# Overlap of the Fourier stage's drains with its matmuls in phase A, bank assignment of the sequence transform, and later waits at the entry to the mLSTM loop

A Trainium2 kernel in raw Bass, reviewed for correctness before it was run.

## The reference

~~~python
import jax, jax.numpy as jnp
from jax import lax
import numpy as np
D_MODEL = 2048
BATCH = 1
SEQ = 512
DEPTH = 1
MLSTM_HEADS = 4
MLSTM_HEAD_DIM = 256
D_MLSTM = MLSTM_HEADS * MLSTM_HEAD_DIM
CHUNK = 128
FOURIER_GROUPS = 4
FOURIER_GROUP_DIM = 256
D_FOURIER = FOURIER_GROUPS * FOURIER_GROUP_DIM
N_BRANCHES = 2
N_EXPERTS = 16
CAPACITY_FACTOR = 2
D_EXPERT = 1024
EPS = 1e-6
N_GATE_COLS = 4 * MLSTM_HEADS
N_IN = 4 * D_MLSTM + D_FOURIER + N_GATE_COLS + N_BRANCHES * D_MODEL
kernel_name = "hybrid_mlstm_fnet_ec_moe_encoder"
def rms_norm(x, g):
    xf = x.astype(jnp.float32)
    y = xf * lax.rsqrt(jnp.mean(xf * xf, axis=-1, keepdims=True) + EPS)
    return (y * g.astype(jnp.float32)).astype(x.dtype)
def _mlstm_scan(q, k, v, log_i, log_f):
    bsz, seq, nh, dh = q.shape
    nc = seq // CHUNK
    def chunks(a):
        a = a.reshape((bsz, nc, CHUNK) + a.shape[2:])
        return jnp.moveaxis(a, (1, 3), (0, 2))
    tril = jnp.tril(jnp.ones((CHUNK, CHUNK), dtype=bool))
    def step(carry, inp):
        c_st, n_st, m_st = carry
        qc, kc, vc, lic, lfc = inp
        b = jnp.cumsum(lfc, axis=-1)
        dmat = b[..., :, None] - b[..., None, :] + lic[..., None, :]
        dmat = jnp.where(tril, dmat, -jnp.inf)
        inter = b + m_st[..., None]
        m_j = jnp.maximum(inter, jnp.max(dmat, axis=-1))
        w = jnp.exp(dmat - m_j[..., None])
        s = jnp.einsum('bhjd,bhsd->bhjs', qc, kc) * w
        sc_inter = jnp.exp(inter - m_j)
        num = jnp.einsum('bhjs,bhse->bhje', s, vc) + sc_inter[..., None] * jnp.einsum('bhed,bhjd->bhje', c_st, qc)
        den = jnp.sum(s, axis=-1) + sc_inter * jnp.einsum('bhd,bhjd->bhj', n_st, qc)
        h = num / jnp.maximum(jnp.abs(den), jnp.exp(-m_j))[..., None]
        b_last = b[..., -1]
        g = b_last[..., None] - b + lic
        m_new = jnp.maximum(b_last + m_st, jnp.max(g, axis=-1))
        wk = jnp.exp(g - m_new[..., None])
        decay = jnp.exp(b_last + m_st - m_new)
        c_new = decay[..., None, None] * c_st + jnp.einsum('bhs,bhse,bhsd->bhed', wk, vc, kc)
        n_new = decay[..., None] * n_st + jnp.einsum('bhs,bhsd->bhd', wk, kc)
        return (c_new, n_new, m_new), h
    init = (jnp.zeros((bsz, nh, dh, dh), jnp.float32),
            jnp.zeros((bsz, nh, dh), jnp.float32),
            jnp.zeros((bsz, nh), jnp.float32))
    _, hs = lax.scan(step, init, (chunks(q), chunks(k), chunks(v), chunks(log_i), chunks(log_f)))
    hs = jnp.moveaxis(hs, (0, 2), (1, 3))
    return hs.reshape(bsz, seq, nh, dh)
def _mixer_block(h, w_in, b_if, mh_g, w_a, w_b, w_out):
    bsz, seq, _ = h.shape
    proj = jnp.einsum('bsd,dn->bsn', h, w_in)
    offs = np.cumsum([D_MLSTM, D_MLSTM, D_MLSTM, D_MLSTM, D_FOURIER, N_GATE_COLS])
    q, k, v, o_pre, u, if_pre, gate_pre = jnp.split(proj, offs, axis=-1)
    shp = (bsz, seq, MLSTM_HEADS, MLSTM_HEAD_DIM)
    qf = q.astype(jnp.float32).reshape(shp) * (MLSTM_HEAD_DIM ** -0.5)
    kf = k.astype(jnp.float32).reshape(shp)
    vf = v.astype(jnp.float32).reshape(shp)
    gates = if_pre.astype(jnp.float32).reshape(bsz, seq, 4, MLSTM_HEADS) + b_if.astype(jnp.float32)
    li_f, lf_f = gates[:, :, 0], jax.nn.log_sigmoid(gates[:, :, 1])
    li_b, lf_b = gates[:, :, 2], jax.nn.log_sigmoid(gates[:, :, 3])
    h_fwd = _mlstm_scan(qf, kf, vf, li_f, lf_f)
    flip = lambda a: jnp.flip(a, axis=1)
    h_bwd = flip(_mlstm_scan(flip(qf), flip(kf), flip(vf), flip(li_b), flip(lf_b)))
    hm = h_fwd + h_bwd
    hm = hm * lax.rsqrt(jnp.mean(hm * hm, axis=-1, keepdims=True) + EPS)
    hm = hm.reshape(bsz, seq, D_MLSTM) * mh_g.astype(jnp.float32)
    hm = (jax.nn.sigmoid(o_pre.astype(jnp.float32)) * hm).astype(h.dtype)
    y_a = jnp.einsum('bsc,cd->bsd', hm, w_a)
    ug = u.astype(jnp.float32).reshape(bsz, seq, FOURIER_GROUPS, FOURIER_GROUP_DIM)
    uf = jnp.fft.fft2(ug, axes=(1, 3), norm='ortho').real.astype(h.dtype)
    y_b = jnp.einsum('bsc,cd->bsd', uf.reshape(bsz, seq, D_FOURIER), w_b)
    g_a, g_b = jnp.split(jax.nn.sigmoid(gate_pre.astype(jnp.float32)), N_BRANCHES, axis=-1)
    merged = (g_a * y_a.astype(jnp.float32) + g_b * y_b.astype(jnp.float32)).astype(h.dtype)
    return jnp.einsum('bsd,de->bse', merged, w_out)
def _expert_choice_ffn(h, w_router, w1, w3, w2):
    bsz, seq, d = h.shape
    cap = CAPACITY_FACTOR * seq // N_EXPERTS
    logits = jnp.einsum('bsd,de->bse', h, w_router).astype(jnp.float32)
    aff = jax.nn.softmax(logits, axis=-1)
    gate, idx = lax.top_k(jnp.swapaxes(aff, 1, 2), cap)
    xg = jax.vmap(lambda hb, ib: hb[ib])(h, idx)
    a = jnp.einsum('becd,edf->becf', xg, w1)
    b = jnp.einsum('becd,edf->becf', xg, w3)
    y = jnp.einsum('becf,efd->becd', jax.nn.silu(a) * b, w2)
    y = y * gate[..., None].astype(y.dtype)
    out = jax.vmap(lambda ib, yb: jnp.zeros((seq, d), yb.dtype).at[ib.reshape(-1)].add(yb.reshape(-1, d)))(idx, y)
    return out
def setup_inputs(seed: int = 0) -> dict:
    key = jax.random.key(seed)
    ks = jax.random.split(key, 16)
    f32 = jnp.float32
    nrm = lambda k, shape, fan_in: jax.random.normal(k, shape, f32) * (fan_in ** -0.5)
    x = jax.random.normal(ks[0], (BATCH, SEQ, D_MODEL), f32)
    norm1_g = 1.0 + 0.02 * jax.random.normal(ks[1], (DEPTH, D_MODEL), f32)
    w_in = nrm(ks[2], (DEPTH, D_MODEL, N_IN), D_MODEL)
    b_i = 0.1 * jax.random.normal(ks[3], (DEPTH, 2, MLSTM_HEADS), f32)
    b_f = 3.0 + 3.0 * jax.random.uniform(ks[4], (DEPTH, 2, MLSTM_HEADS), f32)
    b_if = jnp.stack([b_i[:, 0], b_f[:, 0], b_i[:, 1], b_f[:, 1]], axis=1)
    mh_g = 1.0 + 0.02 * jax.random.normal(ks[5], (DEPTH, D_MLSTM), f32)
    w_a = nrm(ks[6], (DEPTH, D_MLSTM, D_MODEL), D_MLSTM)
    w_b = nrm(ks[7], (DEPTH, D_FOURIER, D_MODEL), D_FOURIER)
    w_out = nrm(ks[8], (DEPTH, D_MODEL, D_MODEL), D_MODEL)
    norm2_g = 1.0 + 0.02 * jax.random.normal(ks[9], (DEPTH, D_MODEL), f32)
    w_router = nrm(ks[10], (DEPTH, D_MODEL, N_EXPERTS), D_MODEL)
    w1 = nrm(ks[11], (DEPTH, N_EXPERTS, D_MODEL, D_EXPERT), D_MODEL)
    w3 = nrm(ks[12], (DEPTH, N_EXPERTS, D_MODEL, D_EXPERT), D_MODEL)
    w2 = nrm(ks[13], (DEPTH, N_EXPERTS, D_EXPERT, D_MODEL), D_EXPERT)
    final_g = 1.0 + 0.02 * jax.random.normal(ks[14], (D_MODEL,), f32)
    return {"x": x, "norm1_g": norm1_g, "w_in": w_in, "b_if": b_if, "mh_g": mh_g,
            "w_a": w_a, "w_b": w_b, "w_out": w_out, "norm2_g": norm2_g,
            "w_router": w_router, "w1": w1, "w3": w3, "w2": w2, "final_g": final_g}
def reference(x, norm1_g, w_in, b_if, mh_g, w_a, w_b, w_out, norm2_g, w_router, w1, w3, w2, final_g):
    for l in range(DEPTH):
        h = rms_norm(x, norm1_g[l])
        x = x + _mixer_block(h, w_in[l], b_if[l], mh_g[l], w_a[l], w_b[l], w_out[l])
        h2 = rms_norm(x, norm2_g[l])
        x = x + _expert_choice_ffn(h2, w_router[l], w1[l], w3[l], w2[l])
    return rms_norm(x, final_g)
_drawn_inputs = setup_inputs
def setup_inputs(seed=0):
    import zlib
    import numpy as np
    out = dict(_drawn_inputs(seed))
    spreads = {}
    factors = {'mh_g': 7.095, 'norm2_g': 4.323, 'final_g': 2.786}
    for name, (base, spread) in spreads.items():
        noise = np.random.default_rng([zlib.crc32(name.encode()), seed]).standard_normal(out[name].shape)
        drawn = base * np.exp(spread * noise) if base else spread * noise
        out[name] = __import__('jax').numpy.asarray(drawn.astype(out[name].dtype))
    for name, factor in factors.items():
        out[name] = (out[name] * factor).astype(out[name].dtype)
    return out
~~~

## The kernel before

This version passed the check below.

Parts that the change does not touch are left out, as marked.

~~~python
from contextlib import ExitStack
import numpy as np
import concourse.bass as bass
from concourse import mybir
ACT = mybir.ActivationFunctionType
ALU = mybir.AluOpType
F32 = mybir.dt.float32
F32R = mybir.dt.float32r
BF16 = mybir.dt.bfloat16
AXX = mybir.AxisListType.X
ds = bass.ds
P = 128
SEQ, D = 512, 2048
NT, KD = SEQ // P, D // P
H, DH = 4, 256
DM = H * DH
KM = DM // P
N_GATE = 4 * H
E, CAP, FE = 16, 64, 1024
KF = FE // P
EPS = 1e-6
NB = 512
COL_Q, COL_K, COL_V, COL_O, COL_U = (DM * i for i in range(5))
COL_IF = 5 * DM
COL_GA = COL_IF + N_GATE
COL_GB = COL_GA + D
MASKED = -1e30
DENSE_RING, DENSE_AHEAD = 4, 3
C_ID, C_IOTA, C_PAIR, C_SELI, C_SELF, C_MASK, C_SELROW = 0, 128, 256, 320, 384, 448, 1472
C_END = C_SELROW + 8 * P
def shape_constants():
# ... lines 32 to 43 left out
    c[:, C_MASK:C_MASK + NB] = np.tile(later, (1, NT))
    c[:, C_MASK + NB:C_MASK + 2 * NB] = np.tile(later.T, (1, NT))
# ... lines 46 to 50 left out
def build(nc, x, norm1_g, w_in, b_if, mh_g, w_a, w_b, w_out, norm2_g, w_router, w1, w3, w2, final_g,
# ... lines 52 to 54 left out
    KB = 1024
    BASE = 16512
    def sb(name, kb, shape, dt=F32):
        return nc.alloc_sbuf_tensor_at(name, shape, dt, offset=BASE + int(kb * KB))
    def sem(name):
        return ctx.enter_context(nc.semaphore(name))
# ... lines 61 to 76 left out
    xin = sb("xin", 140, [P, NT, D])
    vh = sb("vh", 140, [P, NT, 2, NB], F32R)
    vl = sb("vl", 156, [P, NT, 2, NB], F32R)
    uf = sb("uf", 172, [P, KM, NB])
    q_t = sb("q_t", 108, [P, 4, NB])
    k_t = sb("k_t", 116, [P, 4, NB])
# ... lines 83 to 139 left out
    ps = ctx.enter_context(nc.psum_tensor("ps", [P, 8, NB], F32))
# ... lines 141 to 160 left out
    A_N, C_N, D_N, E_N = 12, 32, 12, 16
    A_IT, C_IT, D_IT, E_IT = 2, 2, 4, 2
    A0 = 0
    C0 = A0 + A_N * A_IT
    D0 = C0 + C_N * C_IT
    D2 = D0 + D_N * D_IT
    E0 = D2 + D_N * D_IT
    DENSE = E0 + E_N * E_IT
# ... lines 169 to 176 left out
    dft_hi_ready, dft_lo_ready = sem("dft_hi_ready"), sem("dft_lo_ready")
    uh_ready, ul_ready = sem("uh_ready"), sem("ul_ready")
    v_mm, vh_ready, vl_ready = sem("v_mm"), sem("vh_ready"), sem("vl_ready")
    uf_act, uf_dve = sem("uf_act"), sem("uf_dve")
    gates_mm, g16_ready, gsel_mm = sem("gates_mm"), sem("g16_ready"), sem("gsel_mm")
    rows_dve, rows_act, rows_t = sem("rows_dve"), sem("rows_act"), sem("rows_t")
    cols_ready, wif_hi_ready, wif_lo_ready = sem("cols_ready"), sem("wif_hi_ready"), sem("wif_lo_ready")
    mh_scaled, negm_hi_ready, negm_lo_ready = sem("mh_scaled"), sem("negm_hi_ready"), sem("negm_lo_ready")
    kq_act, kq_dve, v_act, v_dve, o_tanh = (sem("kq_act"), sem("kq_dve"), sem("v_act"), sem("v_dve"),
                                             sem("o_tanh"))
    sel_ready, ones_ready = sem("sel_ready"), sem("ones_ready")
    bc_mm, diag_ready, wgt_ready, sc_mm, p_ready = (sem("bc_mm"), sem("diag_ready"), sem("wgt_ready"),
                                                    sem("sc_mm"), sem("p_ready"))
# ... lines 190 to 223 left out
    E_CH = 24
    RING, E_HI = len(eraw), 3
    @block.sync
    def _(sp):
# ... lines 228 to 236 left out
        sp.dma_start(cst[:, C_MASK:C_END], consts[:, C_MASK:C_END]).then_inc(tables_in, 16)
        for i in range(A_IT):
            for j in range(4 if i == 0 else 0, 8):
                load(A0 + i * A_N, 0, 0, j, row_chunk(w_in, 2 * j, COL_U, i))
# ... lines 241 to 288 left out
    def _(act):
        copy = ACT.Copy
        def split_hi(n0, per, i, j):
            n = n0 + j
            act.wait_ge(raw_in[n % DENSE_RING], i * (per // DENSE_RING * 16) + 16 * (n // DENSE_RING + 1))
            if n >= DENSE_RING:
                act.wait_ge(chunk_used, i * per + (n - DENSE_RING + 1))
            act.activation(hi[:, n % DENSE_RING], raw[:, n % DENSE_RING], copy).then_inc(hi_ready, 1)
        for t in range(NT):
            act.dma_start(xin[:, t], x[t * P:(t + 1) * P, :]).then_inc(x_in[t], 16)
        act.dma_start(g1_col, norm1_g.rearrange("o (k p) -> p (o k)", p=P)).then_inc(vectors_in, 16)
        act.dma_start(g2_col, norm2_g.rearrange("o (k p) -> p (o k)", p=P)).then_inc(vectors_in, 16)
        act.dma_start(mh_col, mh_g.rearrange("o (k p) -> p (o k)", p=P)).then_inc(vectors_in, 16)
        act.dma_start(bif_col, b_if.rearrange("o a (h c) -> (o a h) c", c=1)).then_inc(vectors_in, 16)
        act.dma_start(wif[:], w_in[:, COL_IF:COL_IF + N_GATE].rearrange("(k p) n -> p k n", p=P)).then_inc(vectors_in, 16)
        act.dma_start(dft_raw[:], dft_channel.rearrange("(k p) n -> p k n", p=P)).then_inc(dft_in, 16)
        for t in range(NT):
            act.wait_ge(x_in[t], 16)
            if t:
                act.wait_ge(ss1_ready, t)
            act.activation(junk[:], xin[:, t], ACT.Square, accum_out=ss1[:, t:t + 1]).then_inc(ss1_ready, 1)
        act.wait_ge(vectors_in, 16 * 5)
        for k in range(KD):
            act.wait_ge(xt_mm, k + 1)
            act.activation(xh[:, k], ps[:, k % 8], copy, scale=g1_col[:, k:k + 1]).then_inc(xh_ready, 1)
            if k >= KD - DENSE_AHEAD - 1 and k < KD - 1:
                split_hi(A0, 0, 0, k - (KD - DENSE_AHEAD - 1))
        act.wait_ge(dft_in, 16)
        act.wait_ge(ss1_ready, NT)
        act.activation(dft_hi[:], dft_raw[:], copy).then_inc(dft_hi_ready, 1)
        act.activation(wif_h[:], wif[:], copy).then_inc(wif_hi_ready, 1)
        for i in range(A_IT):
            for j in range(A_N):
                split_hi(A0 + i * A_N, 0, 0, j + DENSE_AHEAD)
                if i == 1 and j == 3:
                    act.wait_ge(gsel_mm, 1)
                    act.activation(r_1[:], ps[0:64, 6], ACT.Abs).then_inc(rows_act, 1)
                    act.wait_ge(rows_act, 1)
                    act.activation(r_2[:], r_1[:], ACT.Exp, scale=-1.0).then_inc(rows_act, 1)
                    act.wait_ge(rows_act, 2)
                    act.activation(r_1[:], r_2[:], ACT.Ln, bias=1.0).then_inc(rows_act, 1)
                if j == 7:
                    act.wait_ge(chunk_used, A0 + i * A_N + 8)
                    for m in range(4):
                        act.activation(uh[:, m], ps[:, m], copy).then_inc(uh_ready, 1)
                    if i == 0:
                        act.wait_ge(gates_mm, 1)
                        act.activation(r_g16[:], ps[0:N_GATE, 7], ACT.Identity, bias=bif_col).then_inc(g16_ready, 1)
                    else:
                        act.wait_ge(rows_t, 1)
                        act.activation(a_col[:], ps[:, 7, 0:256].rearrange("p (t c) -> p t c", t=NT),
                                       copy).then_inc(cols_ready, 1)
                        act.activation(em_col[:], ps[:, 7, 256:512].rearrange("p (t c) -> p t c", t=NT), ACT.Exp,
                                       scale=-1.0).then_inc(cols_ready, 1)
                    for b in range(8):
                        act.wait_ge(v_mm, 8 * i + b + 1)
                        act.activation(vh[:, b % 4, b // 4], ps[:, (4 + b) % 8], copy).then_inc(vh_ready, 1)
                if j == 11:
                    act.wait_ge(chunk_used, A0 + (i + 1) * A_N)
                    for m in range(2):
                        act.activation(uf[:, 4 * i + m], ps[:, 4 + m], copy).then_inc(uf_act, 1)
        act.wait_ge(chunk_used, C0)
        act.activation(negm_h[:], neg_m[:], copy).then_inc(negm_hi_ready, 1)
        def decay_weights(i, hh, ss):
            act.wait_ge(diag_ready, i * 4 + (2 * hh + 2))
            for s in ss:
                if s >= 2:
                    act.wait_ge(p_ready, i * 16 + (8 * hh + 2 * s - 2))
                elif hh:
                    act.wait_ge(p_ready, i * 16 + 8)
                for d in range(2):
                    bias = a_col[:, s, ds(i * 2 + (hh + 32 * d), 1)]
                    act.activation(wgt[:, d, s % 2, s * P:(s + 1) * P], diag[:, d, s * P:(s + 1) * P],
                                   ACT.Exp, bias=bias).then_inc(wgt_ready, 1)
                    rest = slice((s + 1) * P, NB) if d == 0 else slice(0, s * P)
                    if rest.stop > rest.start:
                        act.activation(wgt[:, d, s % 2, rest], ps[:, d, rest],
                                       ACT.Exp, bias=bias).then_inc(wgt_ready, 1)
        def head_squares(i, hh, ts):
            for t in ts:
                act.wait_ge(pv_out, i * 8 + (4 * hh + t + 1))
                if t or hh:
                    act.wait_ge(ssh_ready, i * 8 + (4 * hh + t))
                act.activation(junk_h[:], hcomb[:, t], ACT.Square, scale=DH ** -0.5,
                               accum_out=ssh[:, t:t + 1]).then_inc(ssh_ready, 1)
        with act.Fori(0, C_IT) as i:
            for j in range(C_N):
                split_hi(C0, C_N, i, j + DENSE_AHEAD)
                if j == 7:
                    act.wait_ge(chunk_used, i * C_N + (C0 + 8))
                    for m in range(2):
                        act.activation(k_t[:, m], ps[:, 4 + m], copy).then_inc(kq_act, 1)
                if j == 15:
                    act.wait_ge(chunk_used, i * C_N + (C0 + 16))
                    for m in range(2):
                        act.activation(q_t[:, m], ps[:, m], copy).then_inc(kq_act, 1)
                if j in (17, 18):
                    decay_weights(i, 0, (0, 1) if j == 17 else (2, 3))
                if j == 23:
                    act.wait_ge(chunk_used, i * C_N + (C0 + 24))
                    for t in range(2):
                        act.activation(v_aug[:, t, :, 0:DH], ps[:, 4 + t].rearrange("p (h d) -> p h d", h=2),
                                       copy).then_inc(v_act, 1)
                if j in (24, 25):
                    head_squares(i, 0, (0, 1) if j == 24 else (2, 3))
                if j in (27, 28):
                    decay_weights(i, 1, (0, 1) if j == 27 else (2, 3))
                if j in (29, 30):
                    head_squares(i, 1, (0, 1) if j == 29 else (2, 3))
                if j == 31:
                    act.wait_ge(chunk_used, i * C_N + (C0 + 32))
                    for m in range(4):
                        act.activation(o_t[:, m], ps[:, 4 + m], ACT.Tanh, scale=0.5).then_inc(o_tanh, 1)
        for half, base in ((0, D0), (1, D2)):
            src = hm if half else uf
            if half:
                act.wait_ge(chunk_used, D2)
# ... lines 406 to 409 left out
            for k in range(KM):
                act.activation(bh[:, k], src[:, k], copy,
                               scale=mh_col[:, k:k + 1] if half else 0.5).then_inc(bh_ready, 1)
            if not half:
                act.wait_ge(bl_ready, KM)
            def gated_group(i, first=False, last=False):
                for j in range(D_N):
# ... lines 417 to 423 left out
                    if j >= 8 and last:
                        for k in range(3 * (j - 8), 3 * (j - 7)):
                            act.activation(xh[:, k], merged[:, k], copy).then_inc(mh_ready, 1)
            if half == 0:
                gated_group(0, first=True)
# ... lines 429 to 435 left out
        for k in range(12, KD):
            act.activation(xh[:, k], merged[:, k], copy).then_inc(mh_ready, 1)
        act.wait_ge(chunk_used, E0)
        for t in range(NT):
# ... lines 440 to 449 left out
        def transposed_act(g):
            for c in range(2):
                act.wait_ge(x2t_mm, 4 * g + c + 1)
                act.activation(x2t[:, 4 * g + c], ps[:, 4 * (g % 2) + c], copy).then_inc(x2t_act, 1)
        for g in range(4):
            for j in range(8):
# ... lines 456 to 470 left out
        for t in range(NT):
            act.wait_ge(h2_ready, t + 1)
            act.activation(h2_parts[:, t, 0], h2[:, t], copy).then_inc(part1_ready, 1)
        for t in range(NT):
            act.wait_ge(rem1_ready, t + 1)
            act.activation(h2_parts[:, t, 1], h2[:, t], copy).then_inc(part2_ready, 1)
        def split_ehi(n, c, first=False):
            act.wait_ge(eraw_in[c % RING], n * (E_CH // RING * 16) + 16 * (c // RING + 1))
            if not first:
                act.wait_ge(echunk_used, n * E_CH + (c - E_HI + 1))
            act.activation(ehi[:, c % E_HI], eraw[c % RING][:], copy).then_inc(ehi_ready, 1)
        def gathered_hi(n, half):
            act.wait_ge(gather_mm, 2 * n + (half + 1))
            act.activation(xg[:, 8 * half:8 * half + 8, 0:CAP], ps[:, half].rearrange("p (k n) -> p k n", k=8),
                           copy).then_inc(xgh_ready, 1)
        def onehot_bf16(n):
            act.wait_ge(onehot_ready, n + 1)
            act.activation(onehot_b[:], onehot[:, :, 0:CAP], copy).then_inc(onehot_b_ready, 1)
        onehot_bf16(0)
        act.wait_ge(rest_ready, 2)
# ... lines 491 to 495 left out
        def expert(n, last):
            for c in range(E_CH):
                if c and not (last and c > E_CH - E_HI):
                    split_ehi(n, c + E_HI - 1)
                if 2 <= c <= 9:
                    for blk in (2 * c - 4, 2 * c - 3):
                        act.wait_ge(sc_out_mm, n * 16 + (blk + 1))
                        act.wait_ge(acc_ready, n * 16 + (blk - 1 + 2))
                        act.activation(scattered[:, blk % 2], ps[:, 4 + blk % 4], copy).then_inc(scat_out, 1)
                if c == 15:
                    act.wait_ge(echunk_used, n * E_CH + 16)
                    for b in range(2):
                        act.activation(ab[:, b * NB:(b + 1) * NB], ps[:, 2 + b], copy).then_inc(b_out, 1)
                    act.wait_ge(h_ready, n + 1)
                    act.activation(hx[:, :, 0:CAP], h_f[:].rearrange("p (k n) -> p k n", k=KF),
                                   copy).then_inc(hh_ready, 1)
                if c == 7:
                    act.wait_ge(echunk_used, n * E_CH + 8)
                    for b in range(2):
                        act.activation(ab[:, b * NB:(b + 1) * NB], ps[:, b], copy).then_inc(a_out, 1)
                if c == 9:
                    act.wait_ge(at_mm, n + 1)
# ... lines 518 to 520 left out
                if c == 10:
                    act.wait_ge(onehot_t_mm, n + 1)
                    act.activation(onehot_t[:], ps[:, 1], copy).then_inc(onehot_t_ready, 1)
                if c == 19:
                    gathered_hi(n + 1, 0)
                if c == 22:
                    gathered_hi(n + 1, 1)
                if c == 23:
                    act.wait_ge(echunk_used, n * E_CH + E_CH)
                    act.wait_ge(gate_ready, n + 1)
                    for b in range(4):
                        act.activation(yh[:, b * NB:(b + 1) * NB], ps[:, 4 + b], copy,
                                       scale=gate[:, 0:1]).then_inc(yh_ready, 1)
        with act.Fori(0, E - 1) as n:
# ... lines 535 to 545 left out
    def _(pool):
# ... lines 547 to 555 left out
        pool.wait_ge(dft_lo_ready, 1)
        pool.wait_ge(ul_ready, 4 * A_IT)
        pool.wait_ge(chunk_used, C0)
        pool.memset(v_aug[:, :, :, DH:DH + 1], 1.0).then_inc(ones_ready, 1)
        with pool.Fori(0, C_IT) as i:
            for hh in range(2):
# ... lines 562 to 596 left out
    def _(dve):
# ... lines 598 to 602 left out
                              ALU.subtract).then_inc(lo_ready, 1)
        for t in range(NT):
            dve.wait_ge(rs1_ready, t + 1)
            dve.tensor_scalar(xin[:, t], xin[:, t], rs1[:, t:t + 1], None, ALU.mult).then_inc(x_scaled, 1)
        for k in range(KD):
            dve.wait_ge(xh_ready, k + 1)
            dve.scalar_tensor_tensor(xl[:, k], ps[:, k % 8], g1_col[:, k:k + 1], xh[:, k].bitcast(F32),
                                     ALU.mult, ALU.subtract).then_inc(xl_ready, 1)
            if k >= KD - DENSE_AHEAD - 1 and k < KD - 1:
                split_lo(A0, 0, 0, k - (KD - DENSE_AHEAD - 1))
        dve.wait_ge(dft_hi_ready, 1)
        dve.tensor_tensor(dft_lo[:], dft_raw[:], dft_hi[:].bitcast(F32), ALU.subtract).then_inc(dft_lo_ready, 1)
        dve.wait_ge(wif_hi_ready, 1)
        dve.tensor_tensor(wif_l[:], wif[:], wif_h[:].bitcast(F32), ALU.subtract).then_inc(wif_lo_ready, 1)
        dve.tensor_scalar(mh_col, mh_col, 0.25, None, ALU.mult).then_inc(mh_scaled, 1)
        def log_gates():
            dve.wait_ge(gates_mm, 1)
            dve.memset(r_ones[:], 1.0).then_inc(rows_dve, 1)
            dve.memset(r_b[:], 0.0).then_inc(rows_dve, 1)
            dve.wait_ge(gsel_mm, 1)
            dve.wait_ge(rows_act, 3)
            dve.scalar_tensor_tensor(r_2[:], ps[0:64, 6], 0.0, r_1[:], ALU.min, ALU.subtract).then_inc(rows_dve, 1)
            dve.wait_ge(rows_dve, 3)
            dve.tensor_tensor_scan(r_b[0:4], r_ones[0:4], r_2[0:4], 0.0, ALU.mult, ALU.add).then_inc(rows_dve, 1)
            dve.tensor_tensor_scan(r_b[32:36, ::-1], r_ones[32:36, ::-1], r_2[32:36, ::-1], 0.0,
                                   ALU.mult, ALU.add).then_inc(rows_dve, 1)
            dve.wait_ge(rows_dve, 5)
            dve.tensor_tensor(r_a[:], ps[0:64, 5], r_b[:], ALU.subtract).then_inc(rows_dve, 1)
            dve.memset(r_m[:], 0.0).then_inc(rows_dve, 1)
            dve.wait_ge(rows_dve, 7)
            dve.tensor_tensor_scan(r_m[0:4], r_ones[0:4], r_a[0:4], 0.0, ALU.mult, ALU.max).then_inc(rows_dve, 1)
            dve.tensor_tensor_scan(r_m[32:36, ::-1], r_ones[32:36, ::-1], r_a[32:36, ::-1], 0.0,
                                   ALU.mult, ALU.max).then_inc(rows_dve, 1)
            dve.wait_ge(rows_dve, 9)
            dve.tensor_scalar(neg_m[:], r_m[:], -1.0, None, ALU.mult).then_inc(rows_dve, 1)
            dve.tensor_tensor(r_b[:], r_b[:], r_m[:], ALU.add).then_inc(rows_dve, 1)
        for i in range(A_IT):
            for j in range(A_N):
                split_lo(A0 + i * A_N, 0, 0, j + DENSE_AHEAD)
                if i == 1 and j == 3:
                    log_gates()
                if j == 7:
                    for m in range(4):
                        dve.wait_ge(uh_ready, 4 * i + m + 1)
                        dve.tensor_tensor(ul[:, m], ps[:, m], uh[:, m].bitcast(F32),
                                          ALU.subtract).then_inc(ul_ready, 1)
                    for b in range(8):
                        dve.wait_ge(vh_ready, 8 * i + b + 1)
                        dve.tensor_tensor(vl[:, b % 4, b // 4], ps[:, (4 + b) % 8],
                                          vh[:, b % 4, b // 4].bitcast(F32), ALU.subtract).then_inc(vl_ready, 1)
                if j == 11:
                    dve.wait_ge(chunk_used, A0 + (i + 1) * A_N)
                    for m in range(2, 4):
                        dve.tensor_copy(uf[:, 4 * i + m], ps[:, 4 + m]).then_inc(uf_dve, 1)
        dve.wait_ge(negm_hi_ready, 1)
        dve.tensor_tensor(negm_l[:], neg_m[:], negm_h[:].bitcast(F32), ALU.subtract).then_inc(negm_lo_ready, 1)
        dve.wait_ge(tables_in, 16)
        def mask_diagonal(i, hh):
            for d in range(2):
                dve.wait_ge(bc_mm, i * 4 + (2 * hh + d + 1))
                dve.tensor_tensor(diag[:, d], ps[:, d], cst[:, C_MASK + d * NB:C_MASK + (d + 1) * NB],
                                  ALU.add).then_inc(diag_ready, 1)
        def probabilities(i, hh, ss):
            for s in ss:
                w_seen = (3, 7, 11, 14)[s]
                dve.wait_ge(sc_mm, i * 8 + (4 * hh + s + 1))
                dve.wait_ge(wgt_ready, i * 28 + (14 * hh + w_seen))
                f0 = s * NT - s * (s - 1) // 2
                dve.scalar_tensor_tensor(
                    prob[:, 0, f0:f0 + NT - s].rearrange("p a b -> p (a b)"),
                    ps[:, 2 + s % 2, s * P:NB], DH ** -0.5, wgt[:, 0, s % 2, s * P:NB],
                    ALU.mult, ALU.mult).then_inc(p_ready, 1)
                b0 = s * (s + 1) // 2
                dve.scalar_tensor_tensor(
                    prob[:, 1, b0:b0 + s + 1].rearrange("p a b -> p (a b)"),
                    ps[:, 2 + s % 2, 0:(s + 1) * P], DH ** -0.5, wgt[:, 1, s % 2, 0:(s + 1) * P],
                    ALU.mult, ALU.mult).then_inc(p_ready, 1)
        def head_out(i, hh, ts):
            for t in ts:
                b = 2 * (t % 2)
                dd = den[:, 4 * (t % 2):4 * (t % 2) + 2]
                rr = den[:, 4 * (t % 2) + 2:4 * (t % 2) + 4]
                dve.wait_ge(pv_mm, i * 8 + (4 * hh + t + 1))
                em = em_col[:, t].rearrange("p (d c) -> p d c", d=2)[:, :, ds(i * 2 + hh, 1)]
                row_sum = ps[:, b:b + 2, DH:DH + 1]
                dd3 = dd.rearrange("p (d c) -> p d c", c=1)
                base = 16 * hh + 4 * t
                dve.scalar_tensor_tensor(dd3, row_sum, -1.0, em, ALU.mult, ALU.max).then_inc(c_chain, 1)
                dve.wait_ge(c_chain, i * 32 + (base + 1))
                dve.tensor_tensor(dd3, row_sum, dd3, ALU.max).then_inc(c_chain, 1)
                dve.wait_ge(c_chain, i * 32 + (base + 2))
                dve.reciprocal(rr, dd).then_inc(c_chain, 1)
                dve.wait_ge(c_chain, i * 32 + (base + 3))
                dve.tensor_scalar(hcomb[:, t], ps[:, b, 0:DH], rr[:, 0:1], None, ALU.mult).then_inc(c_chain, 1)
                dve.wait_ge(c_chain, i * 32 + (base + 4))
                dve.scalar_tensor_tensor(hcomb[:, t], ps[:, b + 1, 0:DH], rr[:, 1:2], hcomb[:, t],
                                         ALU.mult, ALU.add).then_inc(pv_out, 1)
        def head_norm(i, hh):
            dve.wait_ge(rsh_ready, i * 2 + (hh + 1))
            for t in range(NT):
                dve.tensor_scalar(hcomb[:, t], hcomb[:, t], rsh[:, t:t + 1], None, ALU.mult).then_inc(hn_ready, 1)
            dve.wait_ge(hn_t, i * 2 + (hh + 1))
            for c in range(2):
                dve.tensor_copy(hm[:, ds(i * 4 + (2 * hh + c), 1)].rearrange("p a b -> p (a b)"),
                                ps[:, c]).then_inc(hm_out, 1)
        with dve.Fori(0, C_IT) as i:
            for j in range(C_N):
# ... lines 710 to 751 left out
        for half, base in ((0, D0), (1, D2)):
            src = hm if half else uf
            dve.wait_ge(mh_scaled, 1)
            for k in range(KM):
# ... lines 756 to 943 left out
    def _(pe):
        def three(dst, wh, wl, mh, ml, first, last):
            pe.matmul(dst, wh, mh, start=first, stop=False)
            pe.matmul(dst, wh, ml, start=False, stop=False)
            return pe.matmul(dst, wl, mh, start=False, stop=last)
        def weights_stationary(n0, per, i, j, mh, ml, bank0, k0, k_total):
            n = n0 + j
            pe.wait_ge(lo_ready, i * per + (n + 1))
            for kk in range(2):
                k = k0 + kk
                for m in range(4):
                    cols = slice(m * P, (m + 1) * P)
                    ins = three(ps[:, bank0 + m], hi[:, n % DENSE_RING, kk, cols], lo[:, n % DENSE_RING, kk, cols],
                                mh[:, k], ml[:, k], k == 0, k == k_total - 1)
            ins.then_inc(chunk_used, 1)
        def tokens_stationary(n0, per, i, j, bank0, k0, k_total):
            n = n0 + j
            pe.wait_ge(lo_ready, i * per + (n + 1))
            for kk in range(2):
                k = k0 + kk
                for t in range(NT):
                    tok = slice(t * P, (t + 1) * P)
                    ins = three(ps[:, bank0 + t], xh[:, k, tok], xl[:, k, tok], hi[:, n % DENSE_RING, kk], lo[:, n % DENSE_RING, kk],
                                k == 0, k == k_total - 1)
            ins.then_inc(chunk_used, 1)
        pe.wait_ge(ident_in, 16)
        for t in range(NT):
            pe.wait_ge(x_scaled, t + 1)
            for k in range(8):
                ins = pe.transpose(ps[:, k, t * P:(t + 1) * P], xin[:, t, k * P:(k + 1) * P], ident)
                if t == NT - 1:
                    ins.then_inc(xt_mm, 1)
        for k in range(8, KD):
            pe.wait_ge(xl_ready, k - 7)
            for t in range(NT):
                ins = pe.transpose(ps[:, k % 8, t * P:(t + 1) * P], xin[:, t, k * P:(k + 1) * P], ident)
            ins.then_inc(xt_mm, 1)
        pe.wait_ge(xl_ready, 12)
        for i in range(A_IT):
            base = A0 + i * A_N
            for j in range(8):
                if i == 0:
                    pe.wait_ge(xl_ready, min(2 * j + 2, KD))
                weights_stationary(base, 0, 0, j, xh, xl, 0, 2 * j, KD)
                if i == 0 and j == 7:
                    pe.wait_ge(wif_lo_ready, 1)
                    for k in range(KD):
                        ins = three(ps[0:N_GATE, 7], wif_h[:, k], wif_l[:, k], xh[:, k], xl[:, k], k == 0, k == KD - 1)
                    ins.then_inc(gates_mm, 1)
                if i == 1 and j == 2:
                    pe.wait_ge(g16_ready, 1)
                    pe.wait_ge(uf_act, 2)
                    pe.wait_ge(uf_dve, 2)
                    pe.matmul(ps[0:64, 5], cst[0:N_GATE, C_SELI:C_SELI + 64], r_g16[:], start=True, stop=True)
                    pe.matmul(ps[0:64, 6], cst[0:N_GATE, C_SELF:C_SELF + 64], r_g16[:], start=True,
                              stop=True).then_inc(gsel_mm, 1)
                if i == 1 and j == 7:
                    pe.wait_ge(rows_dve, 11)
                    for r, row in enumerate((r_a, r_b)):
                        for t in range(NT):
                            at = r * 256 + t * 64
                            ins = pe.transpose(ps[:, 7, at:at + 64], row[:, t * P:(t + 1) * P], ident[0:64, 0:64])
                    ins.then_inc(rows_t, 1)
            if i == 0:
                pe.wait_ge(dft_lo_ready, 1)
            else:
                pe.wait_ge(uf_act, 2 * i)
                pe.wait_ge(uf_dve, 2 * i)
            pe.wait_ge(ul_ready, 4 * i + 4)
            for b in range(8):
                g, t = b // 4, b % 4
                tok = slice(t * P, (t + 1) * P)
                if i == 0 and b == 3:
                    pe.wait_ge(g16_ready, 1)
                if i == 1 and b == 3:
                    pe.wait_ge(cols_ready, 2)
                for k in range(2):
                    ins = three(ps[:, (4 + b) % 8], uh[:, 2 * g + k, tok], ul[:, 2 * g + k, tok],
                                dft_hi[:, k], dft_lo[:, k], k == 0, k == 1)
                ins.then_inc(v_mm, 1)
            pe.wait_ge(vl_ready, 8 * i + 8)
            for t in range(NT):
                n = base + 8 + t
                pe.wait_ge(lo_ready, n + 1)
                for m in range(4):
                    for cs in range(2):
                        c0 = cs * DH + (m % 2) * P
                        ins = three(ps[:, 4 + m], vh[:, t, m // 2, c0:c0 + P], vl[:, t, m // 2, c0:c0 + P],
                                    hi[:, n % DENSE_RING, cs], lo[:, n % DENSE_RING, cs], t == 0 and cs == 0, t == NT - 1 and cs == 1)
                ins.then_inc(chunk_used, 1)
        def decay_rows(i, hh):
            for d in range(2):
                pe.matmul(ps[:, d], sel_pair[:, 2 * hh + d], negm_h[:], start=True, stop=False)
                pe.matmul(ps[:, d], sel_pair[:, 2 * hh + d], negm_l[:], start=False, stop=True).then_inc(bc_mm, 1)
        def scores(i, hh, ss):
            for s in ss:
                if s >= 2:
                    pe.wait_ge(p_ready, i * 16 + (8 * hh + 2 * s - 2))
                elif hh:
                    pe.wait_ge(pv_out, i * 8 + 4)
                for c in range(2):
                    ins = pe.matmul(ps[:, 2 + s % 2], k_t[:, 2 * hh + c, s * P:(s + 1) * P],
                                    q_t[:, 2 * hh + c], start=c == 0, stop=c == 1)
                ins.then_inc(sc_mm, 1)
        def head_product(i, hh, ts):
            pe.wait_ge(p_ready, i * 16 + (8 * hh + 8))
            for t in ts:
                if t >= 2:
                    pe.wait_ge(pv_out, i * 8 + (4 * hh + t - 1))
                b = 2 * (t % 2)
                for s in range(t + 1):
                    f0 = s * NT - s * (s - 1) // 2 + t - s
                    pe.matmul(ps[:, b, 0:DH + 1], prob[:, 0, f0], v_aug[:, s, hh], start=s == 0, stop=s == t)
                for s in range(t, NT):
                    ins = pe.matmul(ps[:, b + 1, 0:DH + 1], prob[:, 1, s * (s + 1) // 2 + t], v_aug[:, s, hh],
                                    start=s == t, stop=s == NT - 1)
                ins.then_inc(pv_mm, 1)
        def head_transpose(i, hh):
            pe.wait_ge(hn_ready, i * 8 + (4 * hh + 4))
            for t in range(NT):
                for c in range(2):
                    ins = pe.transpose(ps[:, c, t * P:(t + 1) * P], hcomb[:, t, c * P:(c + 1) * P], ident)
            ins.then_inc(hn_t, 1)
        pe.wait_ge(uf_act, 2 * A_IT)
        pe.wait_ge(uf_dve, 2 * A_IT)
        pe.wait_ge(ones_ready, 1)
        pe.wait_ge(negm_lo_ready, 1)
        with pe.Fori(0, C_IT) as i:
            for j in range(8):
                weights_stationary(C0, C_N, i, j, xh, xl, 4, 2 * j, KD)
            for j in range(8):
                weights_stationary(C0, C_N, i, 8 + j, xh, xl, 0, 2 * j, KD)
            pe.wait_ge(kq_act, i * 4 + 2)
            pe.wait_ge(kq_dve, i * 4 + 2)
            for j in range(8):
                tokens_stationary(C0, C_N, i, 16 + j, 4, 2 * j, KD)
                if j == 1:
                    pe.wait_ge(kq_act, i * 4 + 4)
                    pe.wait_ge(kq_dve, i * 4 + 4)
                    pe.wait_ge(sel_ready, i + 1)
                    decay_rows(i, 0)
                    scores(i, 0, (0, 1))
            scores(i, 0, (2, 3))
            pe.wait_ge(v_act, i * 2 + 2)
            pe.wait_ge(v_dve, i * 2 + 2)
            for j in range(8):
                weights_stationary(C0, C_N, i, 24 + j, xh, xl, 4, 2 * j, KD)
                if j in (0, 1):
                    head_product(i, 0, (0, 1) if j == 0 else (2, 3))
                if j == 2:
                    head_transpose(i, 0)
                    scores(i, 1, (0, 1))
                if j == 3:
                    pe.wait_ge(hm_out, i * 4 + 2)
                    decay_rows(i, 1)
                if j == 4:
                    scores(i, 1, (2, 3))
                if j in (5, 6):
                    head_product(i, 1, (0, 1) if j == 5 else (2, 3))
                if j == 7:
                    head_transpose(i, 1)
            pe.wait_ge(hm_out, i * 4 + 4)
            pe.wait_ge(o_tanh, i * 4 + 4)
        for half, base in ((0, D0), (1, D2)):
            def gated_group(i, first):
                for j in range(8):
                    weights_stationary(base, D_N, i, j, xh, xl, 0, 2 * j, KD)
                pe.wait_ge(bl_ready, KM * (half + 1))
                if not first:
                    pe.wait_ge(merged_ready, i + D_IT * half)
                for j in range(4):
                    weights_stationary(base, D_N, i, 8 + j, bh, bl, 4, 2 * j, KM)
                pe.wait_ge(sig_tanh, i * 4 + (4 * D_IT * half + 4))
            if half == 0:
                gated_group(0, True)
            with pe.Fori(1 - half, D_IT) as i:
                gated_group(i, False)
        def transpose_x2(g):
            pe.wait_ge(x2_ready, 4 * g + 4)
            for c in range(4):
                for t in range(NT):
                    at = (4 * g + c) * P
                    ins = pe.transpose(ps[:, 4 * (g % 2) + c, t * P:(t + 1) * P], x2[:, t, at:at + P], ident)
                ins.then_inc(x2t_mm, 1)
        def logits(g):
            pe.wait_ge(x2t_act, 2 * g + 2)
            pe.wait_ge(x2t_dve, 2 * g + 2)
            if g == 0:
                pe.wait_ge(wg_ready, 1)
            for t in range(NT):
                for c in range(4):
                    k = 4 * g + c
                    ins = pe.matmul(ps[:, 4 * (g % 2), t * E:(t + 1) * E], x2t[:, k, t * P:(t + 1) * P], wif[:, k],
                                    start=c == 0, stop=c == 3)
            ins.then_inc(logit_mm, 1)
        for g in range(4):
            if g == 1:
# ... lines 1141 to 1255 left out
_INS = ["x", "norm1_g", "w_in", "b_if", "mh_g", "w_a", "w_b", "w_out", "norm2_g", "w_router", "w1", "w3", "w2",
        "final_g"]
def kernel(**inputs):
# ... lines 1259 to 1263 left out
    views = {n: nc.dram_tensor(n, a.shape, mybir.dt.from_np(a.dtype), kind="ExternalInput").ap()
             for n, a in arrays.items()}
    out = nc.dram_tensor("out", (1, SEQ, D), F32, kind="ExternalOutput").ap()
# ... lines 1267 to 1278 left out
~~~

## The change

The change removes stalls of the tensor engine around the two-pass Fourier branch. The channel transform starts when the `ul` slices of its own group are ready, and each sequence-transform step waits only for the `vl` tile it consumes. The second pass accumulates its result in banks 0 to 3, so the first mLSTM projections can begin in banks 4 to 7 while `uf` is still being drained. The waits that stood before the mLSTM loop move to the points where their data or banks are first needed.

~~~diff
--- before.py
+++ after.py
@@ -345,9 +345,9 @@
                         act.activation(vh[:, b % 4, b // 4], ps[:, (4 + b) % 8], copy).then_inc(vh_ready, 1)
                 if j == 11:
                     act.wait_ge(chunk_used, A0 + (i + 1) * A_N)
                     for m in range(2):
-                        act.activation(uf[:, 4 * i + m], ps[:, 4 + m], copy).then_inc(uf_act, 1)
+                        act.activation(uf[:, 4 * i + m], ps[:, 4 * (1 - i) + m], copy).then_inc(uf_act, 1)
         act.wait_ge(chunk_used, C0)
         act.activation(negm_h[:], neg_m[:], copy).then_inc(negm_hi_ready, 1)
         def decay_weights(i, hh, ss):
             act.wait_ge(diag_ready, i * 4 + (2 * hh + 2))
@@ -652,9 +652,9 @@
                                           vh[:, b % 4, b // 4].bitcast(F32), ALU.subtract).then_inc(vl_ready, 1)
                 if j == 11:
                     dve.wait_ge(chunk_used, A0 + (i + 1) * A_N)
                     for m in range(2, 4):
-                        dve.tensor_copy(uf[:, 4 * i + m], ps[:, 4 + m]).then_inc(uf_dve, 1)
+                        dve.tensor_copy(uf[:, 4 * i + m], ps[:, 4 * (1 - i) + m]).then_inc(uf_dve, 1)
         dve.wait_ge(negm_hi_ready, 1)
         dve.tensor_tensor(negm_l[:], neg_m[:], negm_h[:].bitcast(F32), ALU.subtract).then_inc(negm_lo_ready, 1)
         dve.wait_ge(tables_in, 16)
         def mask_diagonal(i, hh):
@@ -1008,28 +1008,29 @@
                 pe.wait_ge(dft_lo_ready, 1)
             else:
                 pe.wait_ge(uf_act, 2 * i)
                 pe.wait_ge(uf_dve, 2 * i)
-            pe.wait_ge(ul_ready, 4 * i + 4)
             for b in range(8):
                 g, t = b // 4, b % 4
                 tok = slice(t * P, (t + 1) * P)
+                if t == 0:
+                    pe.wait_ge(ul_ready, 4 * i + 2 * g + 2)
                 if i == 0 and b == 3:
                     pe.wait_ge(g16_ready, 1)
                 if i == 1 and b == 3:
                     pe.wait_ge(cols_ready, 2)
                 for k in range(2):
                     ins = three(ps[:, (4 + b) % 8], uh[:, 2 * g + k, tok], ul[:, 2 * g + k, tok],
                                 dft_hi[:, k], dft_lo[:, k], k == 0, k == 1)
                 ins.then_inc(v_mm, 1)
-            pe.wait_ge(vl_ready, 8 * i + 8)
             for t in range(NT):
                 n = base + 8 + t
+                pe.wait_ge(vl_ready, 8 * i + 5 + t)
                 pe.wait_ge(lo_ready, n + 1)
                 for m in range(4):
                     for cs in range(2):
                         c0 = cs * DH + (m % 2) * P
-                        ins = three(ps[:, 4 + m], vh[:, t, m // 2, c0:c0 + P], vl[:, t, m // 2, c0:c0 + P],
+                        ins = three(ps[:, 4 * (1 - i) + m], vh[:, t, m // 2, c0:c0 + P], vl[:, t, m // 2, c0:c0 + P],
                                     hi[:, n % DENSE_RING, cs], lo[:, n % DENSE_RING, cs], t == 0 and cs == 0, t == NT - 1 and cs == 1)
                 ins.then_inc(chunk_used, 1)
         def decay_rows(i, hh):
             for d in range(2):
@@ -1063,15 +1064,13 @@
             for t in range(NT):
                 for c in range(2):
                     ins = pe.transpose(ps[:, c, t * P:(t + 1) * P], hcomb[:, t, c * P:(c + 1) * P], ident)
             ins.then_inc(hn_t, 1)
-        pe.wait_ge(uf_act, 2 * A_IT)
-        pe.wait_ge(uf_dve, 2 * A_IT)
-        pe.wait_ge(ones_ready, 1)
-        pe.wait_ge(negm_lo_ready, 1)
         with pe.Fori(0, C_IT) as i:
             for j in range(8):
                 weights_stationary(C0, C_N, i, j, xh, xl, 4, 2 * j, KD)
+            pe.wait_ge(uf_act, 2 * A_IT)
+            pe.wait_ge(uf_dve, 2 * A_IT)
             for j in range(8):
                 weights_stationary(C0, C_N, i, 8 + j, xh, xl, 0, 2 * j, KD)
             pe.wait_ge(kq_act, i * 4 + 2)
             pe.wait_ge(kq_dve, i * 4 + 2)
@@ -1080,11 +1079,13 @@
                 if j == 1:
                     pe.wait_ge(kq_act, i * 4 + 4)
                     pe.wait_ge(kq_dve, i * 4 + 4)
                     pe.wait_ge(sel_ready, i + 1)
+                    pe.wait_ge(negm_lo_ready, 1)
                     decay_rows(i, 0)
                     scores(i, 0, (0, 1))
             scores(i, 0, (2, 3))
+            pe.wait_ge(ones_ready, 1)
             pe.wait_ge(v_act, i * 2 + 2)
             pe.wait_ge(v_dve, i * 2 + 2)
             for j in range(8):
                 weights_stationary(C0, C_N, i, 24 + j, xh, xl, 4, 2 * j, KD)
~~~

## The check

The check is the build for the chip, then a run in the instruction-level simulator with its race detector on. The run must end, and the outputs must be finite and agree with the reference within bounds. The ways it can end:

A. it passes
B. a data race: two accesses to the same memory (SBUF, PSUM or DRAM) that nothing orders, a PSUM bank conflict among them
C. a semaphore race: a wait that different increments can meet, or an increment or clear that is not ordered with a wait and can change what the wait sees
D. deadlock or hang: instructions wait on each other for ever, whether the build finds the cycle, the simulator stops, or the run times out
E. NaN or inf turns up in an output or on the way
F. wrong values: finite, but they differ from the reference by more than the check allows
G. a read of memory that was never written or still holds another tile's data, or an access out of bounds
H. the build refuses the kernel: no space, an operand or instruction that the hardware rules do not allow, or a check of the builder such as low-precision accumulation
I. the chip stops the program with an error

## The review, before the run

**Highest risk: PSUM banks in the sequence transform, second pass.** The channel transform writes `ps[:, (4 + b) % 8]`, so b = 0..3 fill banks 4..7 and b = 4..7 fill banks 0..3. ACT reads each bank into `vh`. DVE then reads the same bank for `vl` and increments `vl_ready` once per b, in order.

The old code waited `vl_ready >= 8*i + 8`, so all eight banks were drained before the next matmul. The new wait, `pe.wait_ge(vl_ready, 8 * i + 5 + t)`, covers b = 0..4+t.

- **As a data wait this is right.** Step t reads `vh/vl[:, t, 0]` and `vh/vl[:, t, 1]`, produced at b = t and b = 4+t.
- **As a bank wait with i = 0 it is right.** The output goes to banks 4..7, read at b = 0..3. All four reads are covered by `vl_ready >= 5`.
- **As a bank wait with i = 1 it is not enough.** The output is `ps[:, 4 * (1 - i) + m]`, banks 0..3. At t = 0 the wait is 13, which is eight from the first pass plus b = 0..4. Only bank 0 is known to be drained. The t = 0 step nevertheless runs m = 0..3 and writes banks 1, 2 and 3 with `start` set, while b = 5, 6 and 7 may still be read by ACT's `vh` copy and DVE's `vl` subtract.

**Whether anything else orders those writes.** The other wait at t = 0 is `lo_ready >= n + 1` with n = 12 + 8 = 20. DVE splits that chunk at its j = 5, before its j = 7 block does any `vl` work. The chunks for t = 1 and t = 2 are split at j = 6 and at the head of j = 7, also before the block. Only t = 3 (split at j = 8) comes after it, and bank 3 was first overwritten at t = 0. `v_mm` runs from PE to ACT and gives nothing back.

Bank 3 is the plainest case. PE issues the b = 7 matmuls and can go straight into t = 0, with no wait that could cover the reads of b = 7.

**Timing may hide it.** Six matmuls of 512 columns stand before each next m, while a drain takes one short ACT copy and one DVE subtract. The values may well come out right. The accesses are still unordered, and a race detector should report PE's write against ACT's or DVE's read. The Trainium skill's page "PSUM — Partial Sum Buffer" says that a TensorE write overlapping another engine's access to the same bank and quadrant is an error, not a stall.

**Checked and found safe:**
- `ul_ready >= 4*i + 2*g + 2`: g = 0 needs `uh/ul` slices 0 and 1 and writes banks 4..7. g = 1 waits for all four slices before writing banks 0..3.
- Bank 7: the `g16_ready` and `cols_ready` waits remain at b = 3. Banks 5 and 6 are covered by `rows_dve >= 11`.
- Second-pass u projections in banks 0..3: the t = 3 step of the first pass waited `vl_ready >= 8`, so all drains are done.
- `uf` reads: ACT and DVE use the same `4 * (1 - i) + m` behind `chunk_used >= 12*(i+1)`. The counts of 2 per pass on `uf_act` and `uf_dve` still meet the waits of 2 and 4.
- Entry to the mLSTM loop: the first eight chunks use banks 4..7, drained by `vl_ready >= 16`. The `uf` waits stand before banks 0..3 are used.
- `negm_lo_ready` precedes `decay_rows`, and `ones_ready` precedes `head_product`. Both waits stay true on the second trip.
- Deadlock: every awaited increment is produced without needing the waiting PE step, and the largest `vl_ready` wait is 16 of 16.
- Shapes, dtypes and accumulation flags are unchanged. Each output bank still starts at t = 0, cs = 0.

**Least trusted place:** the t = 0 step of the second pass, with `vl_ready >= 13` guarding writes to four banks.

Chances: A 7%, B 86%, C 1%, D 1%, E 1%, F 3%, G 1%, H 0%, I 0%.

Forecast: B.

## The result

The version failed with a data race.

~~~text
PsumBankConflict: PSUM bank conflict (core 0): PE WRITE(ps) and the earlier Activation READ(ps) both use PSUM bank 1, partitions 0-31, and nothing orders them: the earlier instruction is Activation instruction #85 and engine PE is only synchronized with Activation instructions through #84. Two engines may not access one 2048-byte PSUM bank within the same 32-partition quadrant at the same time, reads included and whether or not their bytes overlap (here partitions 0-127 on Activation and 0-127 on PE): the bank is one single-ported RAM per partition and the hardware does not arbitrate. On trn2 the NEFF runs to completion and NRT reports TRAINIUM_NC_ERROR_TYPE_PSUM_COLLISION (NRT_EXEC_COMPLETED_WITH_ERR, code 1004), a colliding read can return corrupted data and a colliding Activation or DVE write is mostly dropped; measured for every pairing of a PE write, an Activation read or write and a DVE read or write in one block, clean across quadrants and across banks. Order the two with a semaphore wait, or put them on different banks. (neuron-cc's scheduler fences such pairs, in a pass concourse does not run; Tile serializes the accesses to each PSUM bank.)
Prior Instruction I-1170 : ACT Activation wait:S[v_mm]>=14 out=[dt.float32r@vh_66_set+1536:[[4096, 128], [1, 512]]] in=[dt.float32@ps_set+512:[[4096, 128], [1, 512]], 0, 1, 0] func=ActivationFunctionType.Copy  update:S[vh_ready]++1
Current Instruction I-4845 :  PE Matmult out=[dt.float32@ps_set+512:[[4096, 128], [1, 512]]] in=[dt.float32r@hi_54_set:[[4096, 128], [1, 512]], dt.float32r@vh_66_set+128:[[4096, 128], [1, 128]]] start_tensor_calc=True stop_tensor_calc=False tile_size=(128, 128) tile_position=(0, 0) 
~~~

## The repair

A later version passed the same check. Against the failing version:

~~~diff
--- before.py
+++ after.py
@@ -336,19 +336,19 @@
                         act.activation(r_g16[:], ps[0:N_GATE, 7], ACT.Identity, bias=bif_col).then_inc(g16_ready, 1)
                     else:
                         act.wait_ge(rows_t, 1)
                         act.activation(a_col[:], ps[:, 7, 0:256].rearrange("p (t c) -> p t c", t=NT),
                                        copy).then_inc(cols_ready, 1)
                         act.activation(em_col[:], ps[:, 7, 256:512].rearrange("p (t c) -> p t c", t=NT), ACT.Exp,
                                        scale=-1.0).then_inc(cols_ready, 1)
                     for b in range(8):
                         act.wait_ge(v_mm, 8 * i + b + 1)
-                        act.activation(vh[:, b % 4, b // 4], ps[:, (4 + b) % 8], copy).then_inc(vh_ready, 1)
+                        act.activation(vh[:, b % 4, b // 4], ps[:, (4 * (1 - i) + b) % 8], copy).then_inc(vh_ready, 1)
                 if j == 11:
                     act.wait_ge(chunk_used, A0 + (i + 1) * A_N)
                     for m in range(2):
                         act.activation(uf[:, 4 * i + m], ps[:, 4 * (1 - i) + m], copy).then_inc(uf_act, 1)
         act.wait_ge(chunk_used, C0)
         act.activation(negm_h[:], neg_m[:], copy).then_inc(negm_hi_ready, 1)
         def decay_weights(i, hh, ss):
             act.wait_ge(diag_ready, i * 4 + (2 * hh + 2))
             for s in ss:
@@ -642,19 +642,19 @@
                 if i == 1 and j == 3:
                     log_gates()
                 if j == 7:
                     for m in range(4):
                         dve.wait_ge(uh_ready, 4 * i + m + 1)
                         dve.tensor_tensor(ul[:, m], ps[:, m], uh[:, m].bitcast(F32),
                                           ALU.subtract).then_inc(ul_ready, 1)
                     for b in range(8):
                         dve.wait_ge(vh_ready, 8 * i + b + 1)
-                        dve.tensor_tensor(vl[:, b % 4, b // 4], ps[:, (4 + b) % 8],
+                        dve.tensor_tensor(vl[:, b % 4, b // 4], ps[:, (4 * (1 - i) + b) % 8],
                                           vh[:, b % 4, b // 4].bitcast(F32), ALU.subtract).then_inc(vl_ready, 1)
                 if j == 11:
                     dve.wait_ge(chunk_used, A0 + (i + 1) * A_N)
                     for m in range(2, 4):
                         dve.tensor_copy(uf[:, 4 * i + m], ps[:, 4 * (1 - i) + m]).then_inc(uf_dve, 1)
         dve.wait_ge(negm_hi_ready, 1)
         dve.tensor_tensor(negm_l[:], neg_m[:], negm_h[:].bitcast(F32), ALU.subtract).then_inc(negm_lo_ready, 1)
         dve.wait_ge(tables_in, 16)
         def mask_diagonal(i, hh):
@@ -1008,24 +1008,26 @@
                 pe.wait_ge(dft_lo_ready, 1)
             else:
                 pe.wait_ge(uf_act, 2 * i)
                 pe.wait_ge(uf_dve, 2 * i)
             for b in range(8):
                 g, t = b // 4, b % 4
                 tok = slice(t * P, (t + 1) * P)
                 if t == 0:
                     pe.wait_ge(ul_ready, 4 * i + 2 * g + 2)
+                if i == 1 and b == 2:
+                    pe.wait_ge(ul_ready, 4 * i + 4)
                 if i == 0 and b == 3:
                     pe.wait_ge(g16_ready, 1)
-                if i == 1 and b == 3:
+                if i == 1 and b == 7:
                     pe.wait_ge(cols_ready, 2)
                 for k in range(2):
-                    ins = three(ps[:, (4 + b) % 8], uh[:, 2 * g + k, tok], ul[:, 2 * g + k, tok],
+                    ins = three(ps[:, (4 * (1 - i) + b) % 8], uh[:, 2 * g + k, tok], ul[:, 2 * g + k, tok],
                                 dft_hi[:, k], dft_lo[:, k], k == 0, k == 1)
                 ins.then_inc(v_mm, 1)
             for t in range(NT):
                 n = base + 8 + t
                 pe.wait_ge(vl_ready, 8 * i + 5 + t)
                 pe.wait_ge(lo_ready, n + 1)
                 for m in range(4):
                     for cs in range(2):
                         c0 = cs * DH + (m % 2) * P
~~~

## Which parts matter

Each of these was run through the same check:

- only the part of the repair at lines 345 to 345 (from `act.activation(vh[:, b % 4, b // 4], ps[:, (4 + b) % 8], copy).then_in`) of the failing version: failed with a data race, as before
- only the part of the repair at lines 651 to 651 (from `dve.tensor_tensor(vl[:, b % 4, b // 4], ps[:, (4 + b) % 8],`) of the failing version: failed with a data race ("PsumBankConflict: PSUM bank conflict (core 0): DVE READ(ps) and the earlier PE WRITE(ps) both use PSUM bank 0, partitions 0-31, and nothing orders them: the earlier instruction is PE instruction #678 and engine DVE is only synchronized with PE instructions through #656. Two engines may not access one 2048-byte PSUM bank within the same 32-partition quadrant at the same time, reads included and whether or not their bytes overlap (here partitions 0-127 on PE and 0-127 on DVE): the bank is one single-ported RAM per partition and the hardware does not arbitr")
- only the part of the repair at lines 1017 to 1022 (from `if i == 0 and b == 3:`) of the failing version: failed with a data race ("PsumBankConflict: PSUM bank conflict (core 0): Activation READ(ps) and the earlier PE WRITE(ps) both use PSUM bank 4, partitions 0-31, and nothing orders them: the earlier instruction is PE instruction #675 and engine Activation is only synchronized with PE instructions through #656. Two engines may not access one 2048-byte PSUM bank within the same 32-partition quadrant at the same time, reads included and whether or not their bytes overlap (here partitions 0-127 on PE and 0-127 on Activation): the bank is one single-ported RAM per partition and the har")
- the repair without its part at lines 345 to 345 (from `act.activation(vh[:, b % 4, b // 4], ps[:, (4 + b) % 8], copy).then_in`) of the failing version: failed with a data race ("PsumBankConflict: PSUM bank conflict (core 0): Activation READ(ps) and the earlier PE WRITE(ps) both use PSUM bank 4, partitions 0-31, and nothing orders them: the earlier instruction is PE instruction #675 and engine Activation is only synchronized with PE instructions through #656. Two engines may not access one 2048-byte PSUM bank within the same 32-partition quadrant at the same time, reads included and whether or not their bytes overlap (here partitions 0-127 on PE and 0-127 on Activation): the bank is one single-ported RAM per partition and the har")
- the repair without its part at lines 651 to 651 (from `dve.tensor_tensor(vl[:, b % 4, b // 4], ps[:, (4 + b) % 8],`) of the failing version: failed with a data race ("PsumBankConflict: PSUM bank conflict (core 0): DVE READ(ps) and the earlier PE WRITE(ps) both use PSUM bank 4, partitions 0-31, and nothing orders them: the earlier instruction is PE instruction #678 and engine DVE is only synchronized with PE instructions through #656. Two engines may not access one 2048-byte PSUM bank within the same 32-partition quadrant at the same time, reads included and whether or not their bytes overlap (here partitions 0-127 on PE and 0-127 on DVE): the bank is one single-ported RAM per partition and the hardware does not arbitr")
- the repair without its part at lines 1017 to 1022 (from `if i == 0 and b == 3:`) of the failing version: failed with a data race, as before

## Why

**The fault.** By the code, two edits of the change would each be sound if applied alone to the old kernel, and they are wrong together (neither was run alone). The second pass's result moved to banks 0 to 3 (`ps[:, 4 * (1 - i) + m]`), and the wait for all eight drains became `pe.wait_ge(vl_ready, 8 * i + 5 + t)`. The channel transform still wrote `ps[:, (4 + b) % 8]`, so with i = 1 its last four blocks, b = 4..7, also use banks 0 to 3.

At i = 1, t = 0 the wait is 13: eight counts from the first pass and b = 0..4 of the second. Of banks 0 to 3, only bank 0 is known to be drained. The same step runs m = 0..3 and so writes all four banks. The waits of 14 to 16 at t = 1..3 come after those writes. `lo_ready` adds nothing at t = 0, because chunk 20 is split before DVE starts on `vl` in the second pass.

**The message, counted out.**
- The earlier instruction waits for `v_mm` to reach 14, which is 8 + b + 1 with b = 5. Its output, `vh` + 1536, is `vh[:, 1, 1]`, and its input, `ps` + 512, is bank 1.
- The later instruction takes `vh` + 128 as weights, which is t = 0, m = 1, cs = 0. It uses slot 0 of `hi`, since n = 20 and 20 % 4 = 0, and it writes bank 1 with start set.
- PE is synchronized with ACT "through #84". That fits the copy of b = 4: `vl_ready` 13 implies DVE's b = 4 subtract, which waited for that copy. The copy of b = 5 is #85.

DVE's subtract of b = 5 reads the same bank and is unordered in the same way. The tool stopped at the ACT pair.

**What removes it.** The repair maps the channel transform to `(4 * (1 - i) + b) % 8` on PE, ACT and DVE. With i = 1, b = 0..3 now use banks 0 to 3, and b = 4..7 use banks 4 to 7. The unchanged wait of 13 then covers every read of the four banks that t = 0 overwrites. This is a cure: a semaphore now stands between each read and the write. With i = 0 the expression equals the old one.

**What the runs of parts decide.** All three parts are needed; each alone fails with a race, and so does the repair without any one of them. PE, ACT and DVE must name the same bank for the same b.

- With only the PE part, ACT's read of bank 4 and PE's write of it in #675 are unordered, and ACT is synchronized only through #656. At six matmuls per b, if #656 ends b = 0, #675 opens b = 4, which the new map puts in bank 4.
- With only the DVE part, DVE reads bank 0 against #678. That is also within b = 4, which the old map puts in bank 0.
- For the ACT part alone, and for the repair without the PE part, the printed result is "as before" with no message.

**What they do not separate.** The PE part holds three edits.

- By the code, the bank expression is PE's share of the cure.
- The new `ul_ready` wait at b = 2 follows from it. b = 2 and 3 now write banks 2 and 3, which still hold u projections that DVE reads for `ul`. The wait of 6 covers slices 0 and 1 only. By the code it is needed; the repair without it was not run.
- `cols_ready` moves to b = 7, because bank 7 is now written there. By the code, leaving it at b = 3 would only wait earlier (not run).

A shorter repair would be to wait for `vl_ready` 16 before the second pass's t = 0 step, giving up the overlap there (not run).

## On a chip

It could do harm: the skill page on PSUM says a TensorE write that overlaps a ScalarE or VectorE read of the same bank and quadrant raises `PSUM_COLLISION` (status 1004), and that the colliding read mostly returns wrong data. Nothing in the code prevents the overlap, but whether the two accesses would meet in time depends on how fast the drains run, which no run above shows.

## The review in hindsight

The forecast and the cause were right. The deciding step was to read `vl_ready >= 8 * i + 5 + t` twice, once as a data wait and once as a bank wait, for each pass. As a data wait it holds. As a bank wait it holds at i = 0 and fails at i = 1, "Only bank 0 is known to be drained".

The review then asked whether `lo_ready` or `v_mm` could close the gap. It placed chunk 20's split at DVE's j = 5, before the `vl` block, and that ruled out an accidental ordering.

It called bank 3 "the plainest case", whereas the tool stopped at bank 1 (b = 5 against m = 1). Banks 1, 2 and 3 were all listed, so this differs only in emphasis.

## What to carry to other kernels

When one wait for a whole set of drains is split into per-step waits, check each new count twice: for the data the step reads, and for every PSUM bank the step writes. A step that writes four banks needs each of them drained before its first write to that bank, whichever tile it consumes. When a bank assignment depends on the loop trip, work out every trip with numbers. A remapped bank must change on the writer and on every reader together, and the waits that guarded its former contents must be checked again.
